# A change to a kernel

A Trainium2 kernel in Tile for eight cores. Each change is traced through the code before it is run; then its result is given, and at the end why.

## The inputs

From the reference program:

~~~python
D_MODEL = 2048
BATCH = 1
SEQ = 512
DEPTH = 1
N_META = 16
MIX_WIDTH = D_MODEL
SSM_WIDTH = MIX_WIDTH // 2
ATTN_WIDTH = MIX_WIDTH - SSM_WIDTH
SSM_GROUP_CH = 16
SSM_GROUPS = SSM_WIDTH // SSM_GROUP_CH
SSM_STATE = 64
ATTN_HEAD_DIM = 64
ATTN_HEADS = ATTN_WIDTH // ATTN_HEAD_DIM
Q_BLOCK = 128
D_FF = (11 * D_MODEL) // 4
CONV_W = 3
IN_PROJ = SSM_WIDTH + 3 * ATTN_WIDTH
RMS_EPS = 1e-6
DT_MIN = 1e-3
DT_MAX = 1e-1
kernel_name = "hymba_s5_stickbreak_convffn"
_first_inputs = setup_float32
_narrow_inputs = setup_float32
~~~

The reference program's inputs, by name, type and shape, before any split over the cores:

~~~text
x: bfloat16 [1, 512, 2048]
meta_tokens: bfloat16 [16, 2048]
norm_mix_g: bfloat16 [1, 2048]
w_in: bfloat16 [1, 2048, 4096]
ssm_lambda_re: bfloat16 [1, 64, 64]
ssm_lambda_im: bfloat16 [1, 64, 64]
ssm_log_dt: bfloat16 [1, 64]
ssm_b_re: bfloat16 [1, 64, 64, 16]
ssm_b_im: bfloat16 [1, 64, 64, 16]
ssm_c_re: bfloat16 [1, 64, 16, 64]
ssm_c_im: bfloat16 [1, 64, 16, 64]
ssm_d: bfloat16 [1, 64, 16]
w_glu: bfloat16 [1, 1024, 1024]
b_glu: bfloat16 [1, 1024]
g_ssm_out: bfloat16 [1, 1024]
g_attn_out: bfloat16 [1, 1024]
w_out: bfloat16 [1, 2048, 2048]
norm_ffn_g: bfloat16 [1, 2048]
w_up: bfloat16 [1, 2048, 11264]
conv_w: bfloat16 [1, 3, 11264]
conv_b: bfloat16 [1, 11264]
w_down: bfloat16 [1, 5632, 2048]
norm_final_g: bfloat16 [2048]
~~~

## The kernel

This version passes the check below. Parts that the changes do not touch are left out, as marked.

~~~python
import math
import numpy as np
import concourse.bass as bass
from concourse import mybir
ACT = mybir.ActivationFunctionType
OP = mybir.AluOpType
F32 = mybir.dt.float32
BF = mybir.dt.bfloat16
ds = bass.ds
DUMP = None
EPS = 1e-6
NT = 528
# ... lines 13 to 15 left out
    sp = {k: (None, W8, None) for k in ("ssm_lambda_re", "ssm_lambda_im", "ssm_d")}
    sp["ssm_log_dt"] = (None, W8)
    for k in ("ssm_b_re", "ssm_b_im", "ssm_c_re", "ssm_c_im"):
        sp[k] = (None, W8, None, None)
    for k in ("w_glu", "w_out", "w_down"):
        sp[k] = (None, None, W8)
    for k in ("b_glu", "g_ssm_out", "g_attn_out", "norm_ffn_g"):
        sp[k] = (None, W8)
# ... lines 24 to 26 left out
C_ID, C_TRI, C_NID, C_CV, C_KV, C_END = 0, 128, 256, 384, 450, 467
# ... lines 28 to 37 left out
KT = [(0, 16), (16, 128), (144, 128), (272, 128), (400, 128)]
PARTS = {
    "A": [(0, 14, 2, "E"), (0, 16, 256, ""), (1, 16, 256, ""), (2, 144, 128, "")],
    "B": [(0, 272, 256, ""), (1, 272, 256, ""), (2, 272, 256, ""), (3, 272, 256, ""), (4, 400, 128, "")],
}
TURN = 6.283185
# ... lines 44 to 47 left out
def body(tc, ins, outs):
    nc = tc.nc
    out = outs[0]
    V, S, G, T = nc.vector, nc.scalar, nc.gpsimd, nc.tensor
    GROUPS = [list(range(8))]
    def dump(name, ap, dt=F32):
        if DUMP is None:
            return
        d = nc.dram_tensor("dump_" + name, list(ap.shape), dt)
        nc.sync.dma_start(out=d[:], in_=ap)
        DUMP.append((name, "dump_" + name))
    ctab_d = nc.inline_tensor(const_table(), name="ctab")
    chain = []
    def load(dst, src, depth=3):
        d = nc.sync.dma_start(out=dst, in_=src)
        if len(chain) >= depth:
            tc.add_manual_dep(d.ins, chain[-depth].ins.name,
                              mybir.DependencyInfo(mybir.DependencyClass.Sync, mybir.DependencyReason.DATA), reason="pace the loads")
        chain.append(d)
        return d
    with (
        tc.tile_pool(name="per", bufs=1) as P0,
        tc.psum_pool(name="ps", bufs=8) as PS,
    ):
        def bank(dt=F32):
            return PS.tile([128, 512 if dt == F32 else 1024], dt, name="bank", tag="bank")
        def pt(pool, shape, dt, name, tag=None):
            return pool.tile(shape, dt, name=name, tag=tag or name)
        cb = pt(P0, [128, C_END], BF, "cb")
        identb = cb[:, C_ID:C_ID + 128]
# ... lines 78 to 80 left out
        ones = pt(P0, [128, 128], F32, "ones")
        noneb = pt(P0, [128, 128], BF, "noneb")
        mhalf = pt(P0, [128, 1], F32, "mhalf")
        hpi = pt(P0, [128, 1], F32, "hpi")
        warm = pt(P0, [128, 1], F32, "warm")
        mh = mhalf[:]
        prm = pt(P0, [128, 45], F32, "prm")
        gmix, bglu, gssm, gatt, gffn = prm[:, 0:16], prm[:, 40:41], prm[:, 41:42], prm[:, 42:43], prm[:, 43:45]
# ... lines 89 to 95 stand in the diff
        hgA = [xT[0][:, :, 0:258], xT[1][:, :, 0:258]]
        hgB = [xT[2][:, :, 0:256], xT[3][:, :, 0:256]]
        stF = pt(P0, [128, 8, 5], F32, "stF")
        cw = pt(P0, [128, 6, 8], F32, "cw")
        def rstd_cols(tot, n, pool, name, ncol):
            r = pt(pool, [128, ncol], F32, name)
            V.tensor_scalar(r[:], tot, n, EPS, OP.mult, OP.add)
            G.tensor_tensor(r[:], r[:], mh.to_broadcast([128, ncol]), OP.pow)
            return r
        def rows_from_cols(r, pool, name, widths, total):
# ... lines 106 to 122 left out
        def total(src, ncol, pool, name):
            t = pt(pool, [128, ncol], F32, name)
            V.tensor_reduce(t[:], src[:].rearrange("p r t -> p t r"), mybir.AxisListType.X, OP.add)
            return t
        T0 = [14, 16, 144, 272, 400]
        def col_stats(pool, name, sqts, t0s, off):
            b = bank()
            st = pt(pool, [128, len(t0s)], F32, name)
# ... lines 131 to 136 left out
        mix_ctx = tc.tile_pool(name="mix", bufs=1)
        PM = mix_ctx.__enter__()
        Yg = [pt(PM, [128, 8, 4, 66], BF, f"Yg{h}") for h in range(2)]
        YsA = pt(PM, [128, 8, 258], BF, "YsA")
        YsB = pt(PM, [128, 8, 256], BF, "YsB")
        YaA = pt(PM, [128, 8, 258], BF, "YaA")
        YaB = pt(PM, [128, 8, 256], BF, "YaB")
        stS = pt(PM, [128, 8, 5], F32, "stS")
        stA = pt(PM, [128, 8, 3], F32, "stA")
# ... lines 146 to 152 stand in the diff
        xtok = pt(PM, [128, 5, 256], BF, "xtok")
        Z = pt(PM, [128, 8, 240], BF, "Z")
        M1 = pt(PM, [128, 8, 128], BF, "M1")
        Dd = pt(PM, [128, 8, 128], BF, "Dd")
        M2x = pt(PM, [128, 8, 192], BF, "M2x")
        M3 = pt(PM, [128, 8, 9, 16], BF, "M3")
        M3s = pt(PM, [128, 8, 8, 16], BF, "M3s")
        SIN = pt(PM, [128, 8, 66], F32, "SIN")
        COS = pt(PM, [128, 8, 66], F32, "COS")
        SINs = pt(PM, [128, 8, 66], F32, "SINs")
        r8 = pt(PM, [128, 8, 66], F32, "r8")
        early_ctx = tc.tile_pool(name="early", bufs=1, side="right", reuse_waits="tile")
        PE_ = early_ctx.__enter__()
# ... lines 166 to 173 stand in the diff
                sem = sems.pop(0)
                inc = cc.remote_dma_broadcast_einops(dst, src, remote_sem=sem, repeat=pattern)
                cc.wait_inc(sem, inc, acquire=[dst])
            xs = pt(PE_, [80, 2048], BF, "xs")
            nc.sync.dma_start(out=cb[:], in_=ctab_d[:, :])
            nc.sync.dma_start(out=xs[0:64, :], in_=ins["x"][0])
            nc.sync.dma_start(out=xs[64:80, :], in_=ins["meta_tokens"][:, :])
            pr = pt(PE_, [32, 128], BF, "pr")
            pr3 = pt(PE_, [8, 128], BF, "pr3")
# ... lines 183 to 193 stand in the diff
            win = {}
            def load_win(blk, gate=None):
                win[blk] = PE_.tile([128, 16, 128], BF, name=f"win{blk}", tag=f"win{blk % 3}")
                if gate is not None:
                    V.tensor_copy(win[blk][0:1, 0:16:8, 0:1], gate)
                for hf in range(2):
                    load(win[blk][:, hf * 8:hf * 8 + 8, :], wv[:, hf * 8:hf * 8 + 8, ds(pid * 128 + blk * 1024, 128)], 8)
            load_win(0)
            Bh = pt(PE_, [128, 2, 8, 16], BF, "Bh")
# ... lines 203 to 205 left out
            for ri, nm in enumerate(("ssm_c_re", "ssm_c_im")):
                nc.sync.dma_start(out=Cn[:, ri], in_=ins[nm][0].rearrange("g h p -> (g h) p").unsqueeze(1).to_broadcast([128, 2, 64]))
            mo = pt(PE_, [2, 256], BF, "mo")
            V.memset(onesb[:], 1.0)
            V.memset(ones[:], 1.0)
# ... lines 211 to 234 stand in the diff
                return pt(PP, list(shape), F32, f"sm{n_[0]}")[:]
            def tt(a, b, op, o=None):
                o = sm() if o is None else o
                V.tensor_tensor(o, a, b, op)
# ... lines 239 to 241 left out
                V.tensor_scalar(o, a, s1, s2, op0, op1 if s2 is not None else OP.bypass)
                return o
            def stt(a, s, b, op0, op1, o=None):
                o = sm() if o is None else o
# ... lines 246 to 253 stand in the diff
            x1 = tt(lr, dl, OP.mult)
            kv = cb[:, C_KV:C_KV + 17]
            bk = lambda a: a.unsqueeze(2).to_broadcast([128, 8, 17])
            kvb = kv.unsqueeze(1).to_broadcast([128, 8, 17])
            def round_off(a, shape):
                r, f, m = sm(shape), sm(shape), sm(shape)
                V.tensor_scalar(r, a, MAGIC, MAGIC, OP.add, OP.subtract)
                V.tensor_tensor(f, a, r, OP.subtract)
# ... lines 262 to 292 stand in the diff
            V.tensor_tensor(xk, bk(x1), kvb, OP.mult)
            mag = sm((128, 8, 17))
            S.activation(mag, xk, ACT.Exp)
            tnh = sm()
# ... lines 297 to 312 stand in the diff
            V.scalar_tensor_tensor(angm, angf, -1.0, angf, OP.mult, OP.max)
            s1 = sm(); S.activation(s1, thf, ACT.Sin, scale=TURN)
            s2 = sm(); S.activation(s2, thf, ACT.Sin, scale=TURN / 2)
            sk = sm((128, 8, 17)); S.activation(sk, angf, ACT.Sin, scale=TURN)
# ... lines 317 to 333 left out
            Bst, Bsw, tb = (sm((128, 8, 16)) for _ in range(3))
# ... lines 335 to 340 left out
            ar, ai, nai = (sm((128, 8, 17)) for _ in range(3))
            V.tensor_tensor(ar, ck, mag, OP.mult)
            V.tensor_tensor(ai, sk, mag, OP.mult)
            V.tensor_scalar(nai, ai, -1.0, None, OP.mult)
# ... lines 345 to 358 stand in the diff
                T.transpose(b[:, 0:128], Cn[:, ri].rearrange("p d s -> p (d s)"), identb)
                t = pt(PP, [128, 8, 16], F32, f"Pc{ri}")
                S.copy(t[:].rearrange("p g h -> p (g h)"), b[:, 0:128])
                Pc.append(t)
            Q1, Q2 = sm((128, 8, 9)), sm((128, 8, 9))
            V.tensor_copy(Q1[0:64], ar[0:64, :, 0:9])
# ... lines 365 to 387 stand in the diff
                for g in range(4):
                    for j in range(8):
                        T.matmul(b[:, g * 66:g * 66 + 66], lhsT=Z[:, hf * 4 + g, 112 - 16 * j:240 - 16 * j], rhs=uph[:, j, :],
                                 start=(j == 0), stop=(j == 7), skip_group_check=True)
                S.copy(U[:, hf * 4:hf * 4 + 4, :].rearrange("p g c -> p (g c)"), b[:, 0:264])
# ... lines 393 to 401 stand in the diff
                load(wout[:, hf * 8:hf * 8 + 8, :], ins["w_out"][0, hf * 1024:hf * 1024 + 1024, :].rearrange("(k p) c -> p k c", p=128))
            nc.sync.dma_start(out=mo[:], in_=ins["meta_tokens"][14:16, ds(pid * 256, 256)])
            nc.sync.dma_start(out=pr2[0:1, :], in_=ins["b_glu"][:, :])
            nc.sync.dma_start(out=pr2[1:2, :], in_=ins["g_ssm_out"][:, :])
# ... lines 406 to 408 left out
            crh = pt(PE_, [4, 128], BF, "crh")
            for gv in range(2):
                o = pid * 704 + gv * 5632
                nc.sync.dma_start(out=cr[gv * 4:gv * 4 + 3, :], in_=ins["conv_w"][0, :, ds(o, 704)])
# ... lines 413 to 425 stand in the diff
                bS.append((bs, bx))
                for g in range(4):
# ... lines 428 to 434 stand in the diff
            gs = pt(PP, [128, 8, 66], F32, "gs")
            Ab = pt(PP, [128, 8, 66], BF, "Ab")
            Bb = pt(PP, [128, 8, 66], BF, "Bb")
            for hf in range(2):
                bs, bx = bS[hf]
                sl = slice(hf * 4, hf * 4 + 4)
                fl = lambda t: t[:, sl, :].rearrange("p g c -> p (g c)")
                V.tensor_tensor(fl(Gr), bs[:, 0:264], fl(COS), OP.mult)
                V.tensor_tensor(fl(t2), bx[:, 0:264], fl(SINs), OP.mult)
# ... lines 444 to 450 stand in the diff
                    gg = hf * 4 + g
                    for j in range(8):
                        T.matmul(b[:, g * 128 + 16 * j:g * 128 + 128],
# ... lines 454 to 463 stand in the diff
                    T.matmul(by[:, o:o + 66], lhsT=Dd[:, g0 + g, :], rhs=U[:, g0 + g, :], start=True, stop=False, skip_group_check=True)
# ... lines 465 to 481 stand in the diff
                for i in range(4):
                    for g in range(8):
                        T.matmul(b[:, i * 66:i * 66 + 66], lhsT=Z[:, hf * 4 + i, 112 - 16 * g:240 - 16 * g], rhs=yb[:, g, :],
# ... lines 485 to 495 stand in the diff
                T.transpose(b[:, 8 + i * 8:16 + i * 8], cr[:, i * 128:i * 128 + 128], identb[0:8, 0:8])
            T.transpose(b[:, 48:52], crh[:], identb[0:4, 0:4])
            V.tensor_copy(prm[:, 40:45], b[:, 0:5])
# ... lines 499 to 541 stand in the diff
                    hi, tt_, q0, n, kw, k0, diag = st[(nm, i, e)]
                    pb = bank()
                    for h in range(2):
                        o = h * n
                        T.matmul(pb[0:kw, o:o + n], lhsT=nidb[0:kw, 0:kw], rhs=tt_[0:kw, h, :], start=True, stop=False, skip_group_check=True)
                        later = [] if e else [p for p in PARTS[nm] if p[0] > i]
                        T.matmul(pb[0:kw, o:o + n], lhsT=trib[0:kw, 0:kw], rhs=hi[0:kw, h, :], start=False, stop=not later, skip_group_check=True)
                        for x, (i2, q2, n2, _) in enumerate(later):
                            d = q2 - q0
                            T.matmul(pb[0:kw, o + d:o + n], lhsT=noneb[:, 0:kw], rhs=st[(nm, i2, "")][0][:, h, :], start=False,
                                     stop=(x == len(later) - 1), skip_group_check=True)
                    wt = pt(PT, [128, 2, n], BF, f"wt{nm}{i}{e}")
                    S.activation(wt[0:kw].rearrange("p h n -> p (h n)"), pb[0:kw, 0:2 * n], ACT.Exp)
                    if diag:
                        w = min(n, 128)
# ... lines 557 to 563 stand in the diff
                for grp in ([w for w in wts[nm] if w[5]], [w for w in wts[nm] if not w[5]]):
                    for x, (wt, i, q0, n, kw, e) in enumerate(grp):
                        for h in range(2):
                            T.matmul(ob[:, q0 - c0:q0 - c0 + n], lhsT=vpad[0:kw, i, h, :], rhs=wt[0:kw, h, :],
                                     start=(x == 0 and h == 0), stop=(x == len(grp) - 1 and h == 1), skip_group_check=True)
                send = pt(PT, [128, nq], BF, "asend" + nm)
                V.tensor_scalar(send[:], ob[:, 0:nq], gatt, None, OP.mult)
                sqa = pt(PT, [128, nq], BF, "sqa" + nm)
# ... lines 572 to 589 stand in the diff
            sq = pt(PT, [128, NT], BF, "sqs")
            for hf in range(2):
                b = bank()
                for r in range(8):
                    T.matmul(b[:, 0:264], lhsT=wglu[:, r, :], rhs=Yg[hf][:, r, :, :], start=(r == 0), stop=(r == 7))
                isl = slice(hf * 4, hf * 4 + 4)
                S.activation(th[:, isl, :].rearrange("p i c -> p (i c)"), b[:, 0:264], ACT.Tanh, bias=bgh[:], scale=0.5)
# ... lines 597 to 609 stand in the diff
            hb = pt(PT, [128, 5, 256], BF, "hb")
            hj = pt(PT, [128, 256], BF, "hj")
            stf = pt(PT, [128, 5], F32, "stf")
            V.memset(stf[:], 1.0)
            def wo(j, base, Y):
                t0, w, hf, o, _ = TILES[j]
                b = bank()
# ... lines 617 to 649 stand in the diff
                        T.transpose(bt[m][:, o:o + w], hb[0:w, j, m * 128:m * 128 + 128], identb[0:w, 0:w])
                hx = pt(PT, [128, 2, n], BF, "hx" + nm)
                if hf == 1:
                    bcast(stF[:], stf[:], "R p f -> S p R f")
# ... lines 654 to 669 stand in the diff
    rF = rstd_cols(tot[:], 1.0 / 2048, PF, "rF", 5)
    ag = [pt(PF, [128, 8, 512], BF, f"ag{i}") for i in range(5)]
    agh = pt(PF, [64, 8, 512], BF, "agh")
    ah = pt(PF, [128, 4, 512], BF, "ah")
    fo = [pt(PF, [128, 8, 256], BF, f"fo{t}") for t in range(4)]
    fs = [pt(PF, [128, 8, (1, 1, 1, 2)[t]], F32, f"fs{t}") for t in range(4)]
# ... lines 676 to 683 stand in the diff
    for r in range(8):
        load(wd[:, r], wdv[r, 0:640, :].rearrange("(i p) c -> p i c", p=128))
    load(wdh[0:64], wdv[0:8:2, 640:704, :].rearrange("r p c -> p r c"))
    load(wdh[64:128], wdv[1:8:2, 640:704, :].rearrange("r p c -> p r c"))
    load(gfb[:], ins["norm_final_g"][:].partition_broadcast(128))
    with tc.collective(
        replica_groups=GROUPS,
        shared_outs=[t[:] for t in (agh, *ag, *fo, *fs)],
        sems=15,
    ) as cc:
        sems = list(cc.sems)
# ... lines 695 to 716 left out
        def send(dst, src):
            sem = sems.pop(0)
            inc = cc.remote_dma_broadcast_einops(dst, src, remote_sem=sem, repeat="R p f -> S p R f")
            cc.wait_inc(sem, inc, acquire=[dst])
# ... lines 721 to 727 stand in the diff
            zg = up_evac(bg, "g")
            cg = conv(zg, lambda t: cw[:, i, t:t + 1], "g")
            sg = PW.tile([128, 512], BF, name="sg", tag="sg")
# ... lines 731 to 753 left out
        def down(t, parts, c0=0, cw_=256, last=False):
# ... lines 755 to 763 left out
        def sums(t):
            sem = sems.pop(0)
            inc = cc.remote_dma_broadcast_einops(fs[t][:], fq[t][:], remote_sem=sem, repeat="R p f -> S p R f")
            cc.wait_inc(sem, inc, acquire=[fs[t][:]])
        def evac(t, c0=0, cw_=256):
            b = fb[t + (c0 > 0)]
            fx = PW.tile([128, 256], BF, name="fx", tag="fx")
            jk = PW.tile([128, 256], BF, name="jk", tag="jk")
            fh = PW.tile([128, 256], F32, name="fh", tag="fh")
            h = int(c0 > 0)
            V.tensor_tensor(fh[:, 0:cw_], b[:, 0:cw_], ht[:, 1 + t, c0:c0 + cw_], OP.add)
            S.activation(jk[:, 0:cw_], fh[:, 0:cw_], ACT.Square, accum_out=fq[t][:, h:h + 1])
            V.tensor_tensor(fx[:, 0:cw_], fh[:, 0:cw_], gfb[:, c0:c0 + cw_], OP.mult)
            if c0 + cw_ == 256:
                sums(t)
            sem = sems.pop(0)
            dst = fo[t][:, :, c0:c0 + cw_]
            inc = cc.remote_dma_broadcast_einops(dst, fx[:, 0:cw_], remote_sem=sem, repeat="R p f -> S p R f")
            cc.wait_inc(sem, inc, acquire=[dst])
# ... lines 783 to 812 left out
~~~

## The check

Each version is built for the chip and then run in the instruction-level simulator with its race detector on. The run must end, and the outputs must be finite and agree with the reference within bounds. A version can fail by a data race, a semaphore race, a deadlock, NaN or inf, wrong values, a read of memory that it has not written, or a refusal by the build. The simulator fills memory that was never written with NaN and refuses most reads of bytes that still belong to an earlier tile. Tile gives a tile its slot at its first write; tiles of one tag take their slots in the order in which the code first writes them, while other ready work may be reordered; a deadlock over slots is found when the kernel is built.

## Change 1, to the kernel above

~~~diff
--- before.py
+++ after.py
@@ -89,7 +89,7 @@
         wglu = pt(P0, [128, 8, 128], BF, "wglu")
         wout = pt(P0, [128, 16, 256], BF, "wout")
         wupa = pt(P0, [128, 16, 2, 256], BF, "wupa")
-        wupb = pt(P0, [128, 16, 2, 448], BF, "wupb")
+        wupb = [pt(P0, [128, 8, 2, 448], BF, "wupb0"), None]
         ht = pt(P0, [128, 5, 256], F32, "ht")
         xT = [pt(P0, [128, 8, 264], BF, f"xT{c}") for c in range(4)]
         xTv = [t[:, :, 0:256].rearrange("p r (k t) -> p r k t", k=4) for t in xT]
@@ -146,7 +146,11 @@
         stB = pt(PM, [128, 8, 2], F32, "stB")
         uT = pt(PM, [128, NT], BF, "uT")
         kT = pt(PM, [128, NT], BF, "kT")
-        qz = pt(PM, [128, 2, NT], BF, "qz")
+        qs = pt(PM, [128, NT], BF, "qs")
+        R = pt(PM, [128, NT], F32, "R")
+        rg = pt(PM, [64, 8], F32, "rg")
+        rK = pt(PM, [128, 2, 5], F32, "rK")
+        sgn = pt(PM, [128, 1], F32, "sgn")
         vT = pt(PM, [128, NT], BF, "vT")
         vpad = pt(PM, [128, 5, 2, 128], BF, "vpad")
         U = pt(PM, [128, 8, 66], BF, "U")
@@ -166,8 +170,8 @@
         xr = pt(PE_, [64, 8, 256], BF, "xr")
         with tc.collective(
             replica_groups=GROUPS,
-            shared_outs=[t[:] for t in (*xT, xr, *Yg, YsA, YsB, YaA, YaB, stS, stA, stB, stF)],
-            sems=19,
+            shared_outs=[t[:] for t in (*xT, rg, xr, *Yg, YsA, YsB, YaA, YaB, stS, stA, stB, stF)],
+            sems=20,
         ) as cc:
             sems = list(cc.sems)
             def bcast(dst, src, pattern):
@@ -183,11 +187,11 @@
             pr2 = pt(PE_, [5, 128], BF, "pr2")
             raw = pt(PE_, [128, 8], BF, "raw")
             dup = lambda src, n, w: src.unsqueeze(1).to_broadcast([8, n, w])
+            nc.scalar.dma_start(out=pr[0:16, :], in_=ins["norm_mix_g"][0, :].rearrange("(k p) -> k p", p=128))
             nc.scalar.dma_start(out=raw[:], in_=ins["ssm_log_dt"][0].partition_broadcast(128))
-            nc.scalar.dma_start(out=pr[16:24, :].rearrange("g (d p) -> g d p", d=2), in_=dup(ins["ssm_lambda_re"][0], 2, 64))
             G.memset(mh, -0.5)
+            G.dma_start(out=pr[16:24, :].rearrange("g (d p) -> g d p", d=2), in_=dup(ins["ssm_lambda_re"][0], 2, 64))
             G.dma_start(out=pr[24:32, :].rearrange("g (d p) -> g d p", d=2), in_=dup(ins["ssm_lambda_im"][0], 2, 64))
-            G.dma_start(out=pr[0:16, :], in_=ins["norm_mix_g"][0, :].rearrange("(k p) -> k p", p=128))
             G.dma_start(out=pr3[:].rearrange("g (d h) -> g d h", d=8), in_=dup(ins["ssm_d"][0], 8, 16))
             pid = nc.sync.partition_id()
             wv = ins["w_in"][0].rearrange("(k p) c -> p k c", p=128)
@@ -211,24 +215,28 @@
             V.memset(noneb[:], -1.0)
             V.memset(hpi[:], math.pi / 2)
             V.memset(Z[:], 0.0)
-            V.memset(qz[:], 0.0)
+            V.memset(sgn[0:64], TURN)
+            V.memset(sgn[64:128], -TURN)
             V.memset(vpad[:], 0.0)
             prep_ctx = tc.tile_pool(name="prep", bufs=1, side="right", reuse_waits="tile")
             PP = prep_ctx.__enter__()
             Bz = pt(PP, [128, 8, 15, 16], BF, "Bz")
             V.memset(Bz[:], 0.0)
             S.activation(warm[:], hpi[:], ACT.Exp)
-            ssq = pt(PE_, [80, 2], F32, "ssq")
-            xn = pt(PE_, [80, 2048], BF, "xn")
+            ssq = pt(PE_, [80, 1], F32, "ssq")
+            xj = pt(PE_, [128, 16, 128], BF, "xj", "win2")
             r1 = pt(PE_, [80, 1], F32, "r1")
-            S.activation(xn[:, 0:1024], xs[:, 0:1024], ACT.Square, accum_out=ssq[:, 0:1])
+            dl = pt(PE_, [128, 8], F32, "dl")[:]
+            S.activation(dl, raw[:], ACT.Exp)
+            S.activation(xj[0:80].rearrange("p k c -> p (k c)"), xs[:], ACT.Square, accum_out=ssq[:])
+            def spin(n):
+                b = bank()
+                for _ in range(n):
+                    T.matmul(b[:], lhsT=identb, rhs=Z[:, 0:4, :].rearrange("p a b -> p (a b)")[:, 0:512], start=True, stop=True)
+            spin(4)
             b = b0 = bank(BF)
             T.transpose(b[:, 0:32], pr[:], identb[0:32, 0:32])
             T.transpose(b[:, 32:40], pr3[:], identb[0:8, 0:8])
-            V.scalar_tensor_tensor(xn[:, 1024:2048], xs[:, 1024:2048], 1.0, xs[:, 1024:2048], OP.mult, OP.mult, accum_out=ssq[:, 1:2])
-            V.tensor_tensor(r1[:], ssq[:, 0:1], ssq[:, 1:2], OP.add)
-            V.tensor_scalar(r1[:], r1[:], 1.0 / 2048, EPS, OP.mult, OP.add)
-            G.tensor_tensor(r1[:], r1[:], mh[0:80], OP.pow)
             n_ = [0]
             def sm(shape=(128, 8)):
                 n_[0] += 1
@@ -246,8 +254,20 @@
                 V.scalar_tensor_tensor(o, a, s, b, op0, op1)
                 return o
             V.tensor_copy(prm[:, 0:32], b[:, 0:32])
-            dl = sm()
-            S.activation(dl, raw[:], ACT.Exp)
+            xq = [pt(PE_, [128, 4, 80], BF, f"xq{c}") for c in range(4)]
+            xb = []
+            for c in range(4):
+                b = bank(BF)
+                xb.append(b)
+                for kk in range(4):
+                    T.transpose(b[:, kk * 80:kk * 80 + 80], xs[:, c * 512 + kk * 128:c * 512 + kk * 128 + 128], identb[0:80, 0:80])
+            spin(3)
+            def x_send(c):
+                V.tensor_tensor(xq[c][:], xb[c][:, 0:320].rearrange("p (k t) -> p k t", k=4),
+                                gmix[:, c * 4:c * 4 + 4].unsqueeze(2).to_broadcast([128, 4, 80]), OP.mult)
+                bcast(xTv[c], xq[c][:, :, 0:64], "R p k t -> S p R k t")
+            x_send(0)
+            x_send(1)
             lr0, li = prm[:, 16:24], prm[:, 24:32]
             lr = sm()
             V.tensor_scalar(lr, lr0, -1e-4, None, OP.min)
@@ -262,31 +282,20 @@
                 return f, m
             tht = stt(li, 1.0 / (2 * math.pi), dl, OP.mult, OP.mult)
             thf, _ = round_off(tht, (128, 8))
-            xq = [pt(PE_, [128, 4, 80], BF, f"xq{c}") for c in range(4)]
-            xb = {}
-            def x_scale(c):
-                V.tensor_scalar(xn[:, c * 512:(c + 1) * 512], xs[:, c * 512:(c + 1) * 512], r1[:], None, OP.mult)
-                b = xb[c] = bank(BF)
-                for kk in range(4):
-                    k = c * 4 + kk
-                    T.transpose(b[:, kk * 80:kk * 80 + 80], xn[:, k * 128:k * 128 + 128], identb[0:80, 0:80])
-            def x_send(c):
-                V.tensor_tensor(xq[c][:], xb[c][:, 0:320].rearrange("p (k t) -> p k t", k=4),
-                                gmix[:, c * 4:c * 4 + 4].unsqueeze(2).to_broadcast([128, 4, 80]), OP.mult)
-                bcast(xTv[c], xq[c][:, :, 0:64], "R p k t -> S p R k t")
-            x_scale(0)
-            x_scale(1)
-            x_send(0)
-            x_scale(2)
-            x_send(1)
-            x_scale(3)
+            V.tensor_scalar(r1[:], ssq[:], 1.0 / 2048, EPS, OP.mult, OP.add)
+            G.tensor_tensor(r1[:], r1[:], mh[0:80], OP.pow)
+            bcast(rg[:], r1[0:64], "R p f -> S p (R f)")
             x_send(2)
             x_send(3)
-            sem = sems.pop(0)
-            inc = cc.remote_dma_broadcast_einops(xr[:], xs[0:64, :], remote_sem=sem, rearrange="R p (S c) -> S p R c")
-            cc.wait_inc(sem, inc, acquire=[xr[:]])
-            load_win(2, xq[3][0:1, 0, 0:2].unsqueeze(2))
+            load_win(2, xq[1][0:1, 0, 0:2].unsqueeze(2))
             load_win(1)
+            def proj(blk, bs=None, ks=range(16)):
+                bx, bm = bs or (bank(), bank())
+                for k in ks:
+                    T.matmul(bx[:], lhsT=win[blk][:, k, :], rhs=xTv[k // 4][:, :, k % 4, :], start=(k == 0), stop=(k == 15))
+                    T.matmul(bm[:, 0:16], lhsT=win[blk][:, k, :], rhs=xq[k // 4][:, k % 4, 64:80], start=(k == 0), stop=(k == 15))
+                return bx, bm
+            ub = proj(0, None, range(8))
             V.tensor_copy(Z[:, :, 112:128], identb.rearrange("p (g h) -> p g h", g=8))
             V.tensor_copy(prm[:, 32:40], b0[:, 32:40])
             xk = sm((128, 8, 17))
@@ -297,16 +306,22 @@
             S.activation(tnh, x1, ACT.Tanh, scale=0.5)
             phi = pt(PP, [128, 8, 66], F32, "phi")
             phr = pt(PP, [128, 8, 66], F32, "phr")
+            dgm = pt(PE_, [80, 16], F32, "dgm")
+            dgr = pt(PE_, [64, 8, 64], F32, "dgr")
+            V.tensor_scalar(dgm[:], identb[0:80, 64:80], r1[:], None, OP.mult)
+            G.tensor_copy(Bh[64:128, 0], Bh[0:64, 1])
+            G.tensor_copy(Bh[64:128, 1], Bh[0:64, 0])
+            G.tensor_tensor(dgr[:], identb[0:64, 0:64].unsqueeze(1).to_broadcast([64, 8, 64]),
+                            rg[:].unsqueeze(2).to_broadcast([64, 8, 64]), OP.mult)
             G.tensor_tensor(phi[:], thf.unsqueeze(2).to_broadcast([128, 8, 66]),
                             cb[:, C_CV:C_CV + 66].unsqueeze(1).to_broadcast([128, 8, 66]), OP.mult)
             G.tensor_scalar(phr[:], phi[:], MAGIC, MAGIC, OP.add, OP.subtract)
             G.tensor_tensor(phi[:], phi[:], phr[:], OP.subtract)
-            G.tensor_copy(Bh[64:128, 0], Bh[0:64, 1])
-            G.tensor_copy(Bh[64:128, 1], Bh[0:64, 0])
             G.tensor_copy(r8[:], mag[:, :, 8:9].to_broadcast([128, 8, 66]))
             G.memset(r8[:, :, 0:1], 0.0)
-            for g in range(8):
-                G.tensor_scalar(Dd[:, g, :], identb, prm[:, 32 + g:33 + g], None, OP.mult)
+            G.tensor_copy(rK[0:16, 0, 0:1], r1[64:80])
+            G.tensor_copy(rK[0:64, 0, 1:5], rg[:, 0:8:2])
+            G.tensor_copy(rK[64:128, 0, 1:5], rg[:, 1:8:2])
             ang = sm((128, 8, 17))
             V.tensor_tensor(ang, bk(thf), kvb, OP.mult)
             angf, angm = round_off(ang, (128, 8, 17))
@@ -345,14 +360,6 @@
             R2 = sm((128, 8, 8))
             V.tensor_copy(R2[0:64], nai[0:64, :, 9:17])
             V.tensor_copy(R2[64:128], ai[64:128, :, 9:17])
-            Wf = pt(PP, [128, 8, 9, 16], F32, "Wf")
-            Wt = pt(PP, [128, 8, 9, 16], F32, "Wt")
-            M2b = pt(PP, [128, 8, 8, 16], BF, "M2b")
-            b4 = lambda a: a.unsqueeze(2).to_broadcast([128, 8, 8, 16])
-            q4 = lambda a: a.unsqueeze(3).to_broadcast([128, 8, 8, 16])
-            V.tensor_tensor(Wf[:, :, 0:8, :], b4(Bst), q4(ar[:, :, 9:17]), OP.mult)
-            V.tensor_tensor(Wt[:, :, 0:8, :], b4(Bsw), q4(R2), OP.mult)
-            V.tensor_tensor(M2b[:], Wf[:, :, 0:8, :], Wt[:, :, 0:8, :], OP.add)
             Pc = []
             for ri in range(2):
                 b = bank(BF)
@@ -365,23 +372,31 @@
             V.tensor_copy(Q1[64:128], nai[64:128, :, 0:9])
             V.tensor_copy(Q2[0:64], nai[0:64, :, 0:9])
             V.tensor_scalar(Q2[64:128], ar[64:128, :, 0:9], -1.0, None, OP.mult)
+            Wf = pt(PP, [128, 8, 9, 16], F32, "Wf")
+            Wt = pt(PP, [128, 8, 9, 16], F32, "Wt")
+            Wt3 = pt(PP, [128, 8, 9, 16], F32, "Wt3")
+            M2b = pt(PP, [128, 8, 8, 16], BF, "M2b")
+            b4 = lambda a: a.unsqueeze(2).to_broadcast([128, 8, 8, 16])
+            q4 = lambda a: a.unsqueeze(3).to_broadcast([128, 8, 8, 16])
+            V.tensor_tensor(Wf[:, :, 0:8, :], b4(Bst), q4(ar[:, :, 9:17]), OP.mult)
+            G.tensor_tensor(Wt[:, :, 0:8, :], b4(Bsw), q4(R2), OP.mult)
             bg = lambda a: a[:].unsqueeze(2).to_broadcast([128, 8, 9, 16])
             bq = lambda a: a.unsqueeze(3).to_broadcast([128, 8, 9, 16])
+            G.tensor_tensor(Wt3[:], bg(Pc[1]), bq(Q2), OP.mult)
+            V.tensor_tensor(M2b[:], Wf[:, :, 0:8, :], Wt[:, :, 0:8, :], OP.add)
             V.tensor_tensor(Wf[:], bg(Pc[0]), bq(Q1), OP.mult)
-            V.tensor_tensor(Wt[:], bg(Pc[1]), bq(Q2), OP.mult)
-            V.tensor_tensor(M3[:], Wf[:], Wt[:], OP.add)
+            V.tensor_tensor(M3[:], Wf[:], Wt3[:], OP.add)
             V.tensor_copy(M3s[0:64], M3[64:128, :, 1:9])
             V.tensor_scalar(M3s[64:128], M3[0:64, :, 1:9], -1.0, None, OP.mult)
-            def proj(blk, bs=None, ks=range(16)):
-                bx, bm = bs or (bank(), bank())
-                for k in ks:
-                    T.matmul(bx[:], lhsT=win[blk][:, k, :], rhs=xTv[k // 4][:, :, k % 4, :], start=(k == 0), stop=(k == 15))
-                    T.matmul(bm[:, 0:16], lhsT=win[blk][:, k, :], rhs=xq[k // 4][:, k % 4, 64:80], start=(k == 0), stop=(k == 15))
-                return bx, bm
-            def evac(bs, dst):
-                S.copy(dst[:, 0:16], bs[1][:, 0:16])
-                S.copy(dst[:, 16:NT], bs[0][:])
-            evac(proj(0), uT)
+            proj(0, ub, range(8, 12))
+            bR, bRm = bank(), bank()
+            T.matmul(bR[:], lhsT=ones[0:64, :], rhs=dgr[:].rearrange("p r t -> p (r t)"), start=True, stop=True)
+            T.matmul(bRm[:, 0:16], lhsT=ones[0:80, :], rhs=dgm[:], start=True, stop=True)
+            S.copy(R[:, 16:NT], bR[:])
+            S.copy(R[:, 0:16], bRm[:, 0:16])
+            proj(0, ub, range(12, 16))
+            V.tensor_tensor(uT[:, 0:16], ub[1][:, 0:16], R[:, 0:16], OP.mult)
+            V.tensor_tensor(uT[:, 16:NT], ub[0][:], R[:, 16:NT], OP.mult)
             uph = uT[:].rearrange("p (c j) -> p j c", j=8)
             for hf in range(2):
                 b = bank()
@@ -393,9 +408,10 @@
             S.activation(phr[:], phi[:], ACT.Abs)
             S.activation(SIN[:], phi[:], ACT.Sin, scale=TURN)
             S.activation(COS[:], phr[:], ACT.Sin, scale=-TURN, bias=hpi[:])
-            S.copy(SINs[0:64], SIN[0:64])
-            S.activation(SINs[64:128], SIN[64:128], ACT.Copy, scale=-1.0)
-            S.activation(warm[:], hpi[:], ACT.Gelu_apprx_tanh)
+            S.activation(SINs[:], phi[:], ACT.Sin, scale=sgn[:])
+            for g in range(8):
+                S.activation(Dd[:, g, :], identb, ACT.Copy, scale=prm[:, 32 + g:33 + g])
+            S.activation(warm[:], hpi[:], ACT.Softplus)
             load_win(3)
             load(wglu[:], ins["w_glu"][0].rearrange("(k p) c -> p k c", p=128))
             for hf in range(2):
@@ -413,13 +429,27 @@
                 nc.sync.dma_start(out=cr[gv * 4 + 3:gv * 4 + 4, :], in_=ins["conv_b"][:, ds(o, 704)])
                 nc.sync.dma_start(out=crh[0:3, gv * 64:gv * 64 + 64], in_=ins["conv_w"][0, :, ds(o + 640, 64)])
                 nc.sync.dma_start(out=crh[3:4, gv * 64:gv * 64 + 64], in_=ins["conv_b"][:, ds(o + 640, 64)])
+            att_ctx = tc.tile_pool(name="att", bufs=1)
+            PT = att_ctx.__enter__()
+            wu = ins["w_up"][0].rearrange("(k p) c -> p k c", p=128)
+            for k in range(0, 16, 4):
+                for gv in range(2):
+                    load(wupa[:, k:k + 4, gv, :], wu[:, k:k + 4, ds(pid * 704 + gv * 5632, 256)], 2)
+            def wupb_src(k, n, gv):
+                return wu[:, k:k + n, ds(pid * 704 + gv * 5632 + 256, 448)]
+            for k in range(0, 8, 2):
+                for gv in range(2):
+                    load(wupb[0][:, k:k + 2, gv, :], wupb_src(k, 2, gv), 2)
+            def mm_k(ks, kb=None):
+                return proj(2, kb, ks)
+            kb = mm_k(range(8))
             b = bank(BF)
             for g in range(8):
                 T.transpose(b[:, g * 128:g * 128 + 128], M2b[:, g].rearrange("p j h -> p (j h)"), identb)
             bv = b[:].rearrange("p (g s) -> p g s", g=8)
             S.copy(M2x[:, :, 0:128], bv)
-            S.copy(M2x[:, :, 128:192], bv[:, :, 0:64])
-            kb = proj(2, None, range(8))
+            V.tensor_copy(M2x[:, :, 128:192], bv[:, :, 0:64])
+            mm_k(range(8, 16), kb)
             bS = []
             for hf in range(2):
                 bs, bx = bank(), bank()
@@ -428,7 +458,8 @@
                     gg = hf * 4 + g
                     T.matmul(bs[:, g * 66:g * 66 + 66], lhsT=M2x[:, gg, 0:128], rhs=U[:, gg, :], start=True, stop=True)
                     T.matmul(bx[:, g * 66:g * 66 + 66], lhsT=M2x[:, gg, 64:192], rhs=U[:, gg, :], start=True, stop=True)
-            evac(proj(2, kb, range(8, 16)), kT)
+            S.copy(kT[:, 0:16], kb[1][:, 0:16])
+            S.copy(kT[:, 16:NT], kb[0][:])
             yb = pt(PP, [128, 8, 66], BF, "yb")
             Gr = pt(PP, [128, 8, 66], F32, "Gr", "phi")
             t2 = pt(PP, [128, 8, 66], F32, "t2", "phr")
@@ -444,7 +475,31 @@
                 V.tensor_tensor(fl(Gr), fl(Gr), fl(t2), OP.add)
                 V.tensor_tensor_scan(fl(gs), fl(r8), fl(Gr), 0.0, OP.mult, OP.add)
                 V.tensor_tensor(fl(Ab), fl(gs), fl(COS), OP.mult)
-                V.tensor_tensor(fl(Bb), fl(gs), fl(SIN), OP.mult)
+                G.tensor_tensor(fl(Bb), fl(gs), fl(SIN), OP.mult)
+            qb = proj(1)
+            V.scalar_tensor_tensor(qs[:, 0:16], qb[1][:, 0:16], 0.125, R[:, 0:16], OP.mult, OP.mult)
+            V.scalar_tensor_tensor(qs[:, 16:NT], qb[0][:], 0.125, R[:, 16:NT], OP.mult, OP.mult)
+            V.tensor_scalar(rK[:, 1], rK[:, 0], -1.0, None, OP.mult)
+            st = {}
+            def att_z(nm, sel):
+                for (i, q0, n, e) in [PARTS[nm][x] for x in sel]:
+                    k0, kw = KT[i]
+                    zz = bank()
+                    for h in range(2):
+                        hs = slice(h * 64, h * 64 + 64)
+                        T.matmul(zz[0:kw, h * n:h * n + n], lhsT=kT[hs, k0:k0 + kw], rhs=qs[hs, q0:q0 + n], start=True, stop=True)
+                    z = zz[0:kw, 0:2 * n]
+                    hi = pt(PT, [128, 2, n], BF, f"hi{nm}{i}{e}")
+                    tt_ = pt(PT, [128, 2, n], BF, f"tt{nm}{i}{e}")
+                    S.activation(hi[0:kw].rearrange("p h n -> p (h n)"), z, ACT.Softplus, scale=rK[0:kw, 0, i:i + 1])
+                    S.activation(tt_[0:kw].rearrange("p h n -> p (h n)"), z, ACT.Softplus, scale=rK[0:kw, 1, i:i + 1])
+                    diag = q0 - k0 < kw
+                    if diag:
+                        w = min(n, 128)
+                        G.affine_select(out=hi[0:kw, :, 0:w], in_=hi[0:kw, :, 0:w], pattern=[[0, 2], [1, w]], compare_op=OP.is_gt,
+                                        fill=0.0, base=q0 - k0, channel_multiplier=-1)
+                    st[(nm, i, e)] = (hi, tt_, q0, n, kw, k0, diag)
+            att_z("A", range(4))
             for hf in range(2):
                 b = bank()
                 for g in range(4):
@@ -454,10 +509,12 @@
                                  lhsT=Bz[:, gg, 7 - j:15 - j, :].rearrange("p a h -> p (a h)"),
                                  rhs=M3[:, gg, 0:8 - j, :].rearrange("p a h -> p (a h)"),
                                  start=(j == 0), stop=(j == 7), skip_group_check=True)
-                S.copy(M1[:, hf * 4:hf * 4 + 4, :].rearrange("p g s -> p (g s)"), b[:])
-            qb = proj(1, None, range(8))
+                V.tensor_copy(M1[:, hf * 4:hf * 4 + 4, :].rearrange("p g s -> p (g s)"), b[:])
+            att_z("B", range(5))
+            yps = []
             for hf in range(2):
                 by = bank()
+                yps.append(by)
                 g0 = hf * 4
                 for g in range(4):
                     o = g * 66
@@ -465,17 +522,13 @@
                     T.matmul(by[:, o + 1:o + 66], lhsT=M3[:, g0 + g, 1:9, :], rhs=Ab[:, g0 + g, 0:65], start=False, stop=False, skip_group_check=True)
                     T.matmul(by[:, o + 1:o + 66], lhsT=M3s[:, g0 + g, :, :], rhs=Bb[:, g0 + g, 0:65], start=False, stop=False, skip_group_check=True)
                     T.matmul(by[:, o:o + 66], lhsT=M1[:, g0 + g, :], rhs=U[:, g0 + g, :], start=False, stop=True, skip_group_check=True)
-                S.activation(yb[:, g0:g0 + 4, :].rearrange("p g c -> p (g c)"), by[:, 0:264], ACT.Gelu_apprx_tanh)
-            proj(1, qb, range(8, 16))
-            qs = pt(PP, [128, NT], BF, "qs")
-            S.activation(qs[:, 0:16], qb[1][:, 0:16], ACT.Copy, scale=0.125)
-            S.activation(qs[:, 16:NT], qb[0][:], ACT.Copy, scale=0.125)
-            for hd in range(2):
-                q = slice(hd * 64, hd * 64 + 64)
-                V.tensor_copy(qz[q, hd, :], qs[q, :])
-            dump("yb", yb[:], BF)
-            vb = proj(3, None, range(8))
-            S.activation(warm[:], hpi[:], ACT.Softplus)
+            S.activation(warm[:], hpi[:], ACT.Gelu_apprx_tanh)
+            for hf in range(2):
+                S.activation(yb[:, hf * 4:hf * 4 + 4, :].rearrange("p g c -> p (g c)"), yps[hf][:, 0:264], ACT.Gelu_apprx_tanh)
+            S.activation(warm[:], hpi[:], ACT.Exp)
+            vb = proj(3)
+            V.tensor_copy(vT[:, 0:16], vb[1][:, 0:16])
+            V.tensor_copy(vT[:, 16:NT], vb[0][:])
             yo = [pt(PM, [128, 4, 66], BF, f"yo{h}") for h in range(2)]
             for hf in range(2):
                 b = bank()
@@ -485,11 +538,6 @@
                                  start=(g == 0), stop=(g == 7), skip_group_check=True)
                 V.tensor_copy(yo[hf][:].rearrange("p i c -> p (i c)"), b[:, 0:264])
                 bcast(Yg[hf][:], yo[hf][:], "R p i c -> S p R i c")
-            evac(proj(3, vb, range(8, 16)), vT)
-            dump("uT", uT[:], BF)
-            dump("U", U[:], BF)
-            dump("kT", kT[:], BF)
-            dump("qz", qz[:], BF)
             b = bank(BF)
             T.transpose(b[:, 0:5], pr2[:], identb[0:5, 0:5])
             for i in range(5):
@@ -499,43 +547,13 @@
             V.tensor_copy(cw[:].rearrange("p a b -> p (a b)")[:, 0:44], b[:, 8:52])
             bgh = pt(PM, [128, 1], F32, "bgh")
             V.tensor_scalar(bgh[:], bglu, 0.5, None, OP.mult)
-            wu = ins["w_up"][0].rearrange("(k p) c -> p k c", p=128)
-            for k in range(0, 16, 4):
-                for gv in range(2):
-                    load(wupa[:, k:k + 4, gv, :], wu[:, k:k + 4, ds(pid * 704 + gv * 5632, 256)])
-            for k in range(0, 16, 2):
-                for gv in range(2):
-                    load(wupb[:, k:k + 2, gv, :], wu[:, k:k + 2, ds(pid * 704 + gv * 5632 + 256, 448)])
             for h in range(2):
                 G.tensor_copy(xtok[h * 64:h * 64 + 64, 1:5, :], xr[:, h:8:2, :])
             G.tensor_copy(xtok[0:2, 0, :], mo[:])
             prep_ctx.__exit__(None, None, None)
             early_ctx.__exit__(None, None, None)
-            att_ctx = tc.tile_pool(name="att", bufs=1, side="right", reuse_waits="tile")
-            PT = att_ctx.__enter__()
-            st, zb = {}, {}
-            def att_z(nm):
-                for (i, q0, n, e) in PARTS[nm]:
-                    k0, kw = KT[i]
-                    zz = zb[nm, i, e] = bank()
-                    for h in range(2):
-                        T.matmul(zz[0:kw, h * n:h * n + n], lhsT=kT[:, k0:k0 + kw], rhs=qz[:, h, q0:q0 + n], start=True, stop=True)
-                    att_s(nm, i, q0, n, e)
-            def att_s(nm, i, q0, n, e):
-                k0, kw = KT[i]
-                z = zb[nm, i, e][0:kw, 0:2 * n]
-                sp = pt(PT, [128, 512], F32, "sp", f"sp{len(st) % 3}")[:, 0:2 * n]
-                hi = pt(PT, [128, 2, n], BF, f"hi{nm}{i}{e}")
-                tt_ = pt(PT, [128, 2, n], BF, f"tt{nm}{i}{e}")
-                S.activation(sp[0:kw], z, ACT.Softplus)
-                V.tensor_tensor(tt_[0:kw].rearrange("p h n -> p (h n)"), sp[0:kw], z, OP.subtract)
-                G.tensor_copy(hi[0:kw].rearrange("p h n -> p (h n)"), sp[0:kw])
-                diag = q0 - k0 < kw
-                if diag:
-                    w = min(n, 128)
-                    G.affine_select(out=hi[0:kw, :, 0:w], in_=hi[0:kw, :, 0:w], pattern=[[0, 2], [1, w]], compare_op=OP.is_gt,
-                                    fill=0.0, base=q0 - k0, channel_multiplier=-1)
-                st[(nm, i, e)] = (hi, tt_, q0, n, kw, k0, diag)
+            at2_ctx = tc.tile_pool(name="at2", bufs=1, side="right", reuse_waits="tile")
+            PT = at2_ctx.__enter__()
             wts = {"A": [], "B": []}
             def att_p(nm):
                 for (i, q0, n, e) in PARTS[nm]:
@@ -557,7 +575,6 @@
                         G.affine_select(out=wt[0:kw, :, 0:w], in_=wt[0:kw, :, 0:w], pattern=[[0, 2], [1, w]], compare_op=OP.is_gt,
                                         fill=0.0, base=q0 - k0, channel_multiplier=-1)
                     wts[nm].append((wt, i, q0, n, kw, e))
-            obs = {}
             def att_o(nm):
                 c0, nq = (14, 258) if nm == "A" else (272, 256)
                 ob = bank()
@@ -572,18 +589,22 @@
                 S.activation(sqa[:], ob[:, 0:nq], ACT.Square)
                 Ya, stt_ = (YaA, stA) if nm == "A" else (YaB, stB)
                 bcast(Ya[:], send[:], "R p f -> S p R f")
+                return sqa
+            def att_st(nm, sqa):
+                c0 = 14 if nm == "A" else 272
                 sc = col_stats(PT, "sc" + nm, [sqa], T0[0:3] if nm == "A" else T0[3:5], c0)
-                bcast(stt_[:], sc[:], "R p f -> S p R f")
-                dump("asend" + nm, send[:], BF)
-            att_z("A")
-            att_z("B")
+                bcast((stA if nm == "A" else stB)[:], sc[:], "R p f -> S p R f")
+            att_p("A")
             b = bank(BF)
             for i, (k0, kw) in enumerate(KT):
                 T.transpose(b[0:kw, i * 128:i * 128 + 128], vT[:, k0:k0 + kw], identb)
             for h in range(2):
                 c = slice(h * 64, h * 64 + 64)
-                V.tensor_copy(vpad[0:16, 0, h, c], b[0:16, c])
-                V.tensor_copy(vpad[:, 1:5, h, c], b[:, 128:640].rearrange("p (k c) -> p k c", k=4)[:, :, c])
+                V.tensor_scalar(vpad[0:16, 0, h, c], b[0:16, c], rK[0:16, 0, 0:1], None, OP.mult)
+                V.tensor_tensor(vpad[:, 1:5, h, c], b[:, 128:640].rearrange("p (k c) -> p k c", k=4)[:, :, c],
+                                rK[:, 0, 1:5].unsqueeze(2).to_broadcast([128, 4, 64]), OP.mult)
+            att_p("B")
+            sqA = att_o("A")
             th = pt(PT, [128, 8, 66], F32, "th")
             yg2 = pt(PT, [128, NT], F32, "yg2")
             ysend = pt(PT, [128, NT], BF, "ysend")
@@ -597,13 +618,14 @@
                 V.scalar_tensor_tensor(
                     yg2[:].rearrange("p (c i) -> p i c", i=8)[:, isl, :], th[:, isl, :], 1.0, yo[hf][:], OP.add, OP.mult)
             V.tensor_scalar(ysend[:], yg2[:], 0.5, gssm, OP.mult, OP.mult)
-            dump("ysend", ysend[:], BF)
+            att_st("A", sqA)
             bcast(YsA[:], ysend[:, 14:272], "R p f -> S p R f")
+            S.activation(sq[:], yg2[:], ACT.Square, scale=0.5)
+            sqB = att_o("B")
             bcast(YsB[:], ysend[:, 272:528], "R p f -> S p R f")
-            S.activation(sq[:], yg2[:], ACT.Square, scale=0.5)
-            att_p("A")
             sts = col_stats(PT, "sts", [sq], T0, 0)
             bcast(stS[:], sts[:], "R p f -> S p R f")
+            att_st("B", sqB)
             TILES = [(14, 2, 0, 0, 0), (16, 128, 0, 2, 1), (144, 128, 0, 130, 2), (272, 128, 1, 0, 0), (400, 128, 1, 128, 1)]
             Ysb, Yab = (YsA, YsB), (YaA, YaB)
             hp = pt(PT, [128, 5, 256], F32, "hp")
@@ -617,33 +639,25 @@
                 for r in range(8):
                     T.matmul(b[0:w, 0:256], lhsT=Y[hf][:, r, o:o + w], rhs=wout[:, base + r, :], start=(r == 0), stop=(r == 7))
                 return b[0:w, 0:256]
+            stats = {}
+            def stat(src, ncol, nm):
+                t = total(src, ncol, PT, "tot" + nm)
+                stats[nm] = rstd_cols(t[:], 1.0 / 1024, PT, "r" + nm, ncol)
+            def wo_att(j):
+                w, hf, c = TILES[j][1], TILES[j][2], TILES[j][4]
+                b = wo(j, 8, Yab)
+                r = stats["AB"[hf]]
+                V.scalar_tensor_tensor(hp[0:w, j, :], b, r[0:w, c:c + 1], xtok[0:w, j, :], OP.mult, OP.add)
             def wo_ssm(j):
                 w = TILES[j][1]
                 b = wo(j, 0, Ysb)
-                V.scalar_tensor_tensor(hp[0:w, j, :], b, rS[0:w, j:j + 1], xtok[0:w, j, :], OP.mult, OP.add)
-            att_p("B")
-            att_o("A")
-            totS = total(stS, 5, PT, "totS")
-            rS = rstd_cols(totS[:], 1.0 / 1024, PT, "rS", 5)
-            wo_ssm(1)
-            wo_ssm(2)
-            att_o("B")
-            wo_ssm(3)
-            wo_ssm(4)
-            wo_ssm(0)
-            for hf, tiles in ((0, (1, 2, 0)), (1, (3, 4))):
-                st_, nm, hg = ((stA, "A", hgA), (stB, "B", hgB))[hf]
+                V.scalar_tensor_tensor(ht[0:w, j, :], b, stats["S"][0:w, j:j + 1], hp[0:w, j, :], OP.mult, OP.add)
+                V.tensor_copy(hb[0:w, j, :], ht[0:w, j, :])
+                S.activation(hj[0:w, :], ht[0:w, j, :], ACT.Square, accum_out=stf[0:w, j:j + 1])
+            def h_out(hf, tiles):
+                nm, hg = (("A", hgA), ("B", hgB))[hf]
                 n = (258, 256)[hf]
-                ncol = (3, 2)[hf]
-                tot = total(st_, ncol, PT, "tot" + nm)
-                rA = rstd_cols(tot[:], 1.0 / 1024, PT, "r" + nm, ncol)
                 bt = [bank(BF), bank(BF)]
-                for j in tiles:
-                    t0, w, _, o, c = TILES[j]
-                    b = wo(j, 8, Yab)
-                    V.scalar_tensor_tensor(ht[0:w, j, :], b, rA[0:w, c:c + 1], hp[0:w, j, :], OP.mult, OP.add)
-                    V.tensor_copy(hb[0:w, j, :], ht[0:w, j, :])
-                    S.activation(hj[0:w, :], ht[0:w, j, :], ACT.Square, accum_out=stf[0:w, j:j + 1])
                 for j in tiles:
                     t0, w, _, o, c = TILES[j]
                     for m in range(2):
@@ -654,16 +668,32 @@
                 for m in range(2):
                     S.activation(hx[:, m, :], bt[m][:, 0:n], ACT.Copy, scale=gffn[:, m:m + 1])
                     bcast(hg[m], hx[:, m, :], "R p f -> S p R f")
+            stat(stA, 3, "A")
+            wo_att(1)
+            wo_att(2)
+            wo_att(0)
+            stat(stS, 5, "S")
+            wo_ssm(1)
+            wo_ssm(2)
+            wo_ssm(0)
+            stat(stB, 2, "B")
+            wo_att(3)
+            h_out(0, (1, 2, 0))
+            wo_att(4)
+            wo_ssm(3)
+            wo_ssm(4)
+            h_out(1, (3, 4))
             dump("ht", ht[:], F32)
             S.activation(warm[:], hpi[:], ACT.Silu)
+            at2_ctx.__exit__(None, None, None)
             att_ctx.__exit__(None, None, None)
         mix_ctx.__exit__(None, None, None)
         with (tc.tile_pool(name="ffn", bufs=1, reuse_waits="tile") as PF,
               tc.tile_pool(name="ffw", bufs=2, reuse_waits="tile") as PW):
             ffn(nc, tc, ins, out, pt, PF, PW, bank, load, hgA, hgB, stF, ht, cw, wupa, wupb, identb, mh,
-                total, rstd_cols, rows_from_cols, GROUPS, dump)
+                total, rstd_cols, rows_from_cols, GROUPS, dump, wupb_src)
 def ffn(nc, tc, ins, out, pt, PF, PW, bank, load, hgA, hgB, stF, ht, cw, wupa, wupb, identb, mh,
-        total, rstd_cols, rows_from_cols, GROUPS, dump):
+        total, rstd_cols, rows_from_cols, GROUPS, dump, wupb_src):
     V, S, G, T = nc.vector, nc.scalar, nc.gpsimd, nc.tensor
     HALF = ((hgA, 0, 258), (hgB, 258, 256))
     tot = total(stF, 5, PF, "totF")
@@ -676,8 +706,12 @@
     wd = pt(PF, [128, 8, 5, 256], BF, "wd")
     wdh = pt(PF, [128, 4, 256], BF, "wdh")
     wuph = pt(PF, [128, 16, 2, 64], BF, "wuph")
+    wupb[1] = pt(PF, [128, 8, 2, 448], BF, "wupb1")
+    for k in range(0, 8, 4):
+        for gv in range(2):
+            load(wupb[1][:, k:k + 4, gv, :], wupb_src(8 + k, 4, gv))
     for c in range(2):
-        G.tensor_copy(wuph[:, c * 8:c * 8 + 8], wupb[:, c * 8:c * 8 + 8, :, 384:448])
+        G.tensor_copy(wuph[:, c * 8:c * 8 + 8], wupb[c][:, :, :, 384:448])
     wdv = ins["w_down"][0].rearrange("(r x) c -> r x c", r=8)
     gfb = pt(PF, [128, 256], BF, "gfb")
     V.tensor_copy(wd[0:1, 0, 0, 0:1], ht[0:1, 4, 0:1])
@@ -721,7 +755,7 @@
         def tile_lhs(i, gv):
             if i < 2:
                 return lambda k: wupa[:, k, gv, i * 128:i * 128 + 128]
-            return lambda k: wupb[:, k, gv, i * 128 - 256:i * 128 - 128]
+            return lambda k: wupb[k // 8][:, k % 8, gv, i * 128 - 256:i * 128 - 128]
         def full_tile(i):
             bg = up_mms(tile_lhs(i, 0))
             bv = up_mms(tile_lhs(i, 1))
~~~

### Trace

1. Hunks in order.
 - `wupb` becomes a list: `wupb0` of [128,8,2,448] now, the second half later in `PF`.
 - `qz` goes. `qs`, `R`, `rg`, `rK` and `sgn` join pool `PM`.
 - `rg` joins `shared_outs`, and `sems` goes from 19 to 20.
 - Parameter loads swap queues.
 - `xj` takes tag `win2`, `spin` is added, `dl` moves to `PE_`, and `xs` is transposed unscaled.
 - The x sends move. A send of `rg` is added, and the block that sends `xr` is removed.
 - `dgm`, `dgr` and three writes into `rK` appear. `Wt3` is added.
 - `proj(0)` is split, and `R` is built by matmul on `ones`.
 - `SINs` comes from a Sin with `sgn`. `Dd` moves to the Scalar engine.
 - Pool `att` opens early, `att_z` runs early with two Softplus calls, and `at2` opens later.
 - The output projection takes attention first, then ssm. ffn loads `wupb1`.

2. PSUM banks of the early part, with 8 slots. `spin(4)` writes one bank that nobody reads, so it frees after its own matmuls. `b0` holds one until `prm[:, 32:40]` is copied. The four `xb` banks hold until `x_send(0..3)`. `spin(3)` takes one and `ub` takes two. The peak is 1+4+1+2 = 8, and the readers of `xb` come before `ub` in the code. No cycle appears. Later `ub` (2), the `Cn` banks and `bR`, `bRm` stay below 8.

3. Does tag `win2` conflict? `xj` is written only by the Square activation and has no reader. `load_win(2, xq[1]...)` writes the same tag afterwards, gated by a Vector copy. The tag has one slot and the first writes come in code order, so it closes.

4. Is the deferred rstd right? `proj` now contracts unscaled x. uT is multiplied by `R`, `qs` by 0.125 and `R`, and v by `rK[:, 0, ...]`. kT stays raw, with `rK` as the Softplus scale. Softplus(-s·z) equals Softplus(s·z) - s·z, the old `tt_`. For `bR`, lhsT `ones[0:64, :]` and rhs `dgr`, diagonal in the token, give bR[m, r·64+t] = rg[t, r]. `dgm` uses `identb[0:80, 64:80]`, which selects partitions 64 to 79. The algebra agrees.

5. Who writes `rK`, of shape [128, 2, 5]? The writes are `rK[0:16, 0, 0:1]` from `r1[64:80]`, `rK[0:64, 0, 1:5]` from `rg[:, 0:8:2]`, and `rK[64:128, 0, 1:5]` from `rg[:, 1:8:2]`. Block i=1 covers ranks 0 and 1, and i=4 covers ranks 6 and 7, which fits KT. Column 0 has only partitions 0 to 15 written. Then `V.tensor_scalar(rK[:, 1], rK[:, 0], -1.0, None, OP.mult)` reads all 128 partitions of columns 0 to 4.
 Is there a memset of `rK`? The name is new, so any memset would be in the diff. The memsets added there are for `sgn` only, and that for `vpad` is older. So `rK[16:128, 0, 0]` is read unwritten. The result lands in `rK[16:128, 1, 0]`, which no Softplus uses, because i=0 has kw = 16. The outputs would not show it, but the read itself is of memory nobody wrote.

6. What replaces the removed `xr` send? The old lines were `inc = cc.remote_dma_broadcast_einops(xr[:], xs[0:64, :], ... rearrange="R p (S c) -> S p R c")` with `cc.wait_inc(sem, inc, acquire=[xr[:]])`. The plus lines of that hunk are the r1 computation, `bcast(rg...)`, `load_win(2, ...)`, `proj` and `ub`. None of them names `xr`, and no later hunk sends to it.
 `xr` remains in `shared_outs`, and the kept line `G.tensor_copy(xtok[h * 64:h * 64 + 64, 1:5, :], xr[:, h:8:2, :])` still reads it.
 The semaphores can be counted. After the change the pops are xT 4, rg 1, Yg 2, Ys 2, Ya 2, stS, stA and stB 3, stF 1 and hg 4, which is 19 of the 20 declared. The old count was 19 with `xr` in place of `rg`. The spare semaphore is the one that the missing send would have taken.
 So `xr`, 64 partitions by 4096 bytes, has no writer on any core. `xtok` feeds `hp` in `wo_att`, then `ht` and the output. This read happens on every schedule.

7. Is `xs` still complete for the other users? Square reads `xs[:]`, and the transposes read `xs[:, c*512 + ...]` with 80 rows. Both follow the two DMAs into `xs`, and Tile orders them.

8. Is the `rg` send ordered? `r1` is made by Vector and then by a Pool pow, and `bcast(rg[:], r1[0:64], ...)` follows. The `wait_inc` has `acquire=[dst]`, so readers `dgr` and `rK` wait. `dgm` reads `r1` on Vector after the Pool op, by a Tile dependency.

9. The heads of q and k sit in partition halves: lhsT `kT[hs, ...]` and rhs `qs[hs, ...]` both start at 0 or both at 64, so the row groups match. Two heads write different columns of one bank from different row tiles: rows 0–63 and rows 64–127. The Trainium skill's PSUM page warns that different row tiles must not write one bank at the same time, with software keeping them apart. The two matmuls have no wait printed between them, and queue order alone does not cover row tiles. This is a possible collision that depends on whether the check models row tiles.

10. `SINs` uses `scale=sgn[:]`, with TURN in partitions 0–63 and -TURN in 64–127, both written by memset. `Dd` takes `scale=prm[:, 32+g]`, which is written earlier. `Bb` and `Wt3` on Pool read SBUF only, so there is no illegal PSUM operand.

11. Space. `wupb` gives back 14336 bytes. The `hi` and `tt` tiles in the early `att` pool take 2·4·(642+1152) = 14352 bytes. `xn` gives back 4096, while `Wt3` (4608) and `dgr` (2048) are added. The total cannot be formed because other sizes are left out, and the growth is small.

12. Pool order: `at2` exits, then `att`, then `mix`. `prep` and `early` exit before `at2` opens on the right. `wupb[1]` is loaded in ffn before `wuph` copies `wupb[c]` and before `tile_lhs` uses index k // 8. These close.

13. Weighing. Two reads of unwritten bytes are certain on every schedule: `rK` column 0, met first on Vector, and `xr` on Pool, which also reaches the result. If the read were tolerated, the NaN fill would flow from `xr` through `xtok` and `hp` to the output, which would be E instead. The row-tile overlap is only possible. The forecast is a failure by reading memory that was never written.

Verdict before the run: it reads memory that it has not written, or goes out of bounds (chance of passing: 4 in 100).

### Result

The version failed with a data race.

~~~text
concourse.bass_interp.WorkerRaceCondition: Worker process crashed during simulation: 1 (exit code 1), 2 (exit code 1), 3 (exit code 1), 4 (exit code 1), 5 (exit code 1), 6 (exit code 1), 7 (exit code 1), 8 (exit code 1)
Worker 1 raised bass_rust.PsumBankConflict: PSUM bank conflict (core 0): PE WRITE(bank_688) and the earlier PE WRITE(bank_688) both use PSUM bank 1, partitions 0-31, and nothing orders them: the earlier instruction is PE instruction #426 and engine PE is only synchronized with PE instructions through #424. PSUM collision: two Tensor Engine matmuls from different row tiles (stationary operands at SBUF partitions 0 and 64, tiling mode 64x32) write the same PSUM bank quadrant (partitions 0-15 and 0-15) without ordering. The PE array runs different row tiles of one tiling mode concurrently; on trn [cut]
Prior Instruction I-689 :  PE Matmult wait:S[DVE_88]>=85 out=[dt.float32@bank_688_set:[[512, 16], [1, 2]]] in=[dt.bfloat16@qs_135_set+14:[[528, 64], [1, 2]], dt.bfloat16@kT_134_set:[[528, 64], [1, 16]]] start_tensor_calc=True stop_tensor_calc=True tile_size=(64, 32) tile_position=(0, 0) ldweights=False  layer=timed_kernel
Current Instruction I-690 :  PE Matmult out=[dt.float32@bank_688_set+2:[[512, 16], [1, 2]]] in=[dt.bfloat16@qs_135_set+33806:[[528, 64], [1, 2]], dt.bfloat16@kT_134_set+33792:[[528, 64], [1, 16]]] start_tensor_calc=True stop_tensor_calc=True tile_size=(64, 32) tile_position=(64, 0) ldweights=False  update:S[PE_88]+=2 layer=timed_kernel
Prior Instruction Traceback:
File "kernel.py", line 47, in kernel
body(tc, ins, outs)
File "kernel.py", line 502, in body
att_z("A", range(4))
File "kernel.py", line 490, in att_z
T.matmul(zz[0:kw, h * n:h * n + n], lhsT=kT[hs, k0:k0 + kw], rhs=qs[hs, q0:q0 + n], start=True, stop=True)
~~~

## Trying a fix

Step 9 found it: I-689 and I-690 are the heads' `zz` matmuls, tile positions (0, 0) and (64, 0), in `bank_688`, unordered. Each head needs its own bank and Softplus calls. Steps 5 and 6 also hold: `rK` needs a memset and `xr` its send.

~~~diff
--- before.py
+++ after.py
@@ -218,4 +218,5 @@
             V.memset(sgn[0:64], TURN)
             V.memset(sgn[64:128], -TURN)
+            V.memset(rK[:], 1.0)
             V.memset(vpad[:], 0.0)
             prep_ctx = tc.tile_pool(name="prep", bufs=1, side="right", reuse_waits="tile")
@@ -288,4 +289,7 @@
             x_send(2)
             x_send(3)
+            sem = sems.pop(0)
+            inc = cc.remote_dma_broadcast_einops(xr[:], xs[0:64, :], remote_sem=sem, rearrange="R p (S c) -> S p R c")
+            cc.wait_inc(sem, inc, acquire=[xr[:]])
             load_win(2, xq[1][0:1, 0, 0:2].unsqueeze(2))
             load_win(1)
@@ -485,13 +489,13 @@
                 for (i, q0, n, e) in [PARTS[nm][x] for x in sel]:
                     k0, kw = KT[i]
-                    zz = bank()
+                    zs = [bank(), bank()]
                     for h in range(2):
                         hs = slice(h * 64, h * 64 + 64)
-                        T.matmul(zz[0:kw, h * n:h * n + n], lhsT=kT[hs, k0:k0 + kw], rhs=qs[hs, q0:q0 + n], start=True, stop=True)
-                    z = zz[0:kw, 0:2 * n]
+                        T.matmul(zs[h][0:kw, 0:n], lhsT=kT[hs, k0:k0 + kw], rhs=qs[hs, q0:q0 + n], start=True, stop=True)
                     hi = pt(PT, [128, 2, n], BF, f"hi{nm}{i}{e}")
                     tt_ = pt(PT, [128, 2, n], BF, f"tt{nm}{i}{e}")
-                    S.activation(hi[0:kw].rearrange("p h n -> p (h n)"), z, ACT.Softplus, scale=rK[0:kw, 0, i:i + 1])
-                    S.activation(tt_[0:kw].rearrange("p h n -> p (h n)"), z, ACT.Softplus, scale=rK[0:kw, 1, i:i + 1])
+                    for h in range(2):
+                        S.activation(hi[0:kw, h, :], zs[h][0:kw, 0:n], ACT.Softplus, scale=rK[0:kw, 0, i:i + 1])
+                        S.activation(tt_[0:kw, h, :], zs[h][0:kw, 0:n], ACT.Softplus, scale=rK[0:kw, 1, i:i + 1])
                     diag = q0 - k0 < kw
                     if diag:
~~~

The two row tiles now write different banks, and a bank is written again only after its Softplus reads. Eight slots suffice, since those reads wait on nothing later. The `xr` send takes the twentieth semaphore and needs no new SBUF; the memset fills `rK` before the Pool copies. The remaining risk is a second fault in the reordered later half, which the stopped run never reached, or a bound on the values. Chance of passing: 77 in 100.

The patched version passed the check.

The pass confirms that the patched version builds and clears the check; it was not run on a chip. One bank per head cures the fault and keeps the half-partition slices, at the price of two banks and four Softplus calls a part instead of one and two. The forecast's "takes the twentieth semaphore" is loose: `sems.pop(0)` gives the `xr` send the sixth, and the pops total 20. No run tested the `rK` or `xr` hunk alone.

## Why change 1 failed

The deciding rule is in the message and on the Trainium skill's PSUM page: different row tiles of one tiling mode may not write one bank quadrant at once, and software must order them. Issue order does not.

Before the change, `qz` was zeroed and each head filled its own half, so both matmuls contracted over all 128 partitions and used the same rows.

The fault is real on a chip too: for such pairs of writes the PSUM page measured error 1004 at 4 or more fp32 columns and silently wrong sums at 1-2.

The trace in hindsight. Step 9 found the place, then left it open with "depends on whether the check models row tiles", and step 13 ranked it "only possible". The first trip, `(0, 14, 2, "E")`, was not run by hand. With n=2 and kw=16, both outputs lie on partitions 0-15 of one bank, and the two calls are adjacent with no wait. The detector judges missing order, so the fault does not depend on how the two happen to be timed.

Step 13 assumed that a read of unwritten memory would decide the run. `V.tensor_scalar(rK[:, 1], rK[:, 0], ...)` is printed before `att_z`, but on Vector, after the two writes of `qs`. The two matmuls read only `kT` and `qs`, so nothing makes them wait for the `rK` line, and the printed order did not settle which came first. The `xr` read by `G.tensor_copy(xtok...)` comes after `att_z` in the code.

Both of those faults are real in the code: `rK` partly unwritten and `xr` without a sender. What they would report is not known, since no run met them alone. The patched version has neither. The counts of 19 pops and 14352 bytes hold.

To carry over. When an edit replaces a zero-padded 128-partition contraction by half-partition slices, check whether the matmuls starting at partitions 0 and 64 write the same PSUM bank and quadrant in one tiling mode with no wait or explicit drain between them; queue order does not separate different row tiles of one tiling mode.
